# A change to a kernel

A Trainium2 kernel in raw Bass. Each change is traced through the code before it is run; then its result is given, and at the end why.

## The inputs

From the reference program:

~~~python
D_MODEL = 1024
BATCH = 1
SEQ = 512
DEPTH = 2
DEC_BATCH = 8
DEC_SEQ = 4
PAST_LEN = 2048
PAGE_SIZE = 128
HEAD_DIM = 64
A_HEADS = 4
B_HEADS = 6
C_HEADS = 6
A_W = A_HEADS * HEAD_DIM
B_W = B_HEADS * HEAD_DIM
C_W = C_HEADS * HEAD_DIM
MIX_W = A_W + B_W + C_W
CHUNK = 128
PATTERNS = ((128, 1), (512, 4), (2048, 16))
MAX_WINDOW = 2048
QBLK = 128
ROT_DIM = HEAD_DIM // 4
ROPE_THETA = 500000.0
CONV_W = 4
DELTA_CHUNK = 64
N_GROUPS = 4
EXP_PER_GROUP = 8
N_EXPERTS = N_GROUPS * EXP_PER_GROUP
TOP_K = 2
D_EXPERT = 256
MOE_TOKEN_BLOCK = 1024
EPS = 1e-6
PROJ_SIZES = (A_W, A_W, B_W, B_W, B_W, C_W, C_W, C_W, C_W, C_HEADS, C_HEADS)
PROJ_W = 2 * A_W + 3 * B_W + 4 * C_W + 2 * C_HEADS
kernel_name = 'hymba_gmlp_dilated_gdn_hmoe_step'
_drawn_inputs = setup_inputs
def setup_inputs(seed: int = 0) -> dict:
    key = jax.random.key(seed)
    ks = jax.random.split(key, 24)
    f32 = jnp.float32
    win_rows = min(MAX_WINDOW, PAST_LEN)
    def nrm(k, shape, scale):
        return jax.random.normal(k, shape, f32) * scale
    dt = jnp.exp(jax.random.uniform(ks[13], (DEPTH, C_HEADS), f32, math.log(1e-3), math.log(1e-1)))
    return {
        'x_prompt': nrm(ks[0], (BATCH, SEQ, D_MODEL), 1.0),
        'x_sample': nrm(ks[1], (DEC_BATCH, DEC_SEQ, D_MODEL), 1.0),
        'cache_win_k': nrm(ks[2], (DEPTH, DEC_BATCH, win_rows, B_HEADS, HEAD_DIM), 1.0),
        'cache_win_v': nrm(ks[3], (DEPTH, DEC_BATCH, win_rows, B_HEADS, HEAD_DIM), 1.0),
        'state_conv': nrm(ks[4], (DEPTH, DEC_BATCH, CONV_W - 1, 3 * C_W), 1.0),
        'state_delta': nrm(ks[5], (DEPTH, DEC_BATCH, C_HEADS, HEAD_DIM, HEAD_DIM), 0.1),
        'norm1_g': 1.0 + nrm(ks[6], (DEPTH, D_MODEL), 0.1),
        'w_in': nrm(ks[7], (DEPTH, D_MODEL, PROJ_W), D_MODEL ** -0.5),
        'a_vnorm_g': 1.0 + nrm(ks[8], (DEPTH, A_W), 0.1),
        'a_ws': nrm(ks[9], (DEPTH, A_HEADS, CHUNK, CHUNK), CHUNK ** -0.5),
        'a_bs': 1.0 + nrm(ks[10], (DEPTH, A_HEADS, CHUNK), 0.1),
        'c_conv_w': nrm(ks[11], (DEPTH, CONV_W, 3 * C_W), 0.5),
        'c_a_log': jnp.log(jax.random.uniform(ks[12], (DEPTH, C_HEADS), f32, 1.0, 16.0)),
        'c_dt_bias': dt + jnp.log(-jnp.expm1(-dt)),
        'c_norm_g': 1.0 + nrm(ks[14], (DEPTH, HEAD_DIM), 0.1),
        'w_out': nrm(ks[15], (DEPTH, MIX_W, D_MODEL), MIX_W ** -0.5),
        'norm2_g': 1.0 + nrm(ks[16], (DEPTH, D_MODEL), 0.1),
        'w_group': nrm(ks[17], (DEPTH, D_MODEL, N_GROUPS), D_MODEL ** -0.5),
        'w_router': nrm(ks[18], (DEPTH, D_MODEL, N_EXPERTS), D_MODEL ** -0.5),
        'w1': nrm(ks[19], (DEPTH, N_EXPERTS, D_MODEL, D_EXPERT), D_MODEL ** -0.5),
        'w3': nrm(ks[20], (DEPTH, N_EXPERTS, D_MODEL, D_EXPERT), D_MODEL ** -0.5),
        'w2': nrm(ks[21], (DEPTH, N_EXPERTS, D_EXPERT, D_MODEL), D_EXPERT ** -0.5),
        'final_g': 1.0 + nrm(ks[22], (D_MODEL,), 0.1),
    }
def setup_inputs(seed=0):
    import zlib
    import numpy as np
    out = dict(_drawn_inputs(seed))
    spreads = {}
    factors = {}
    for name, (base, spread) in spreads.items():
        noise = np.random.default_rng([zlib.crc32(name.encode()), seed]).standard_normal(out[name].shape)
        drawn = base * np.exp(spread * noise) if base else spread * noise
        out[name] = __import__('jax').numpy.asarray(drawn.astype(out[name].dtype))
    for name, factor in factors.items():
        out[name] = (out[name] * factor).astype(out[name].dtype)
    return out
~~~

## The kernel

This version passes the check below. Parts that the changes do not touch are left out, as marked.

~~~python
from contextlib import ExitStack
import numpy as np
import concourse.bass as bass
from concourse import mybir
F32 = mybir.dt.float32
U32 = mybir.dt.uint32
I32 = mybir.dt.int32
ALU = mybir.AluOpType
ACT = mybir.ActivationFunctionType
AX = mybir.AxisListType.X
DEPTH, D, SEQ, DB, DS, PAST = 2, 1024, 512, 8, 4, 2048
NP, KT = SEQ // 128, D // 128
NT = NP + 1
NS = DB * DS
NTOK = SEQ + NS
HD, AH, BH, CH = 64, 4, 6, 6
AW, BW, CW = AH * HD, BH * HD, CH * HD
# ... lines 18 to 21 left out
NE, NG, DE, CAP = 32, 4, 256, 64
# ... lines 23 to 32 left out
SLOT = 6144
PLACES = 5
WIN = 2048
FAR = (WIN - 512) // (16 * 32)
def constants():
# ... lines 38 to 81 left out
    kd = np.concatenate([16 * (32 * j + i // 4) + i % 4 for j in range(FAR)])
    kr = np.concatenate([WIN - 512 + 4 * np.arange(128) + a for a in range(4)])
# ... lines 84 to 111 left out
STEPS = BH * NP
OUT_ORDER = [NP] + list(range(NP))
BATCHES = (slice(0, NT - 2), slice(NT - 2, NT))
def place(t):
    return OUT_ORDER.index(t)
# ... lines 117 to 122 stand in the diff
    if n < 6:
        name, g = ("bq", "bk")[n % 2], n // 2
# ... lines 125 to 129 left out
def schedule():
# ... lines 131 to 145 left out
    for t in range(NT):
        def side(point, t=t):
            for n in beside(t, point):
# ... lines 149 to 159 stand in the diff
            side(2)
            a += [("N4", t)]
            v += [("N4T", t)]
        v += [("M1", t)]
        if t < NP:
# ... lines 165 to 170 left out
            for m, b in enumerate((32, 64)):
                a += [("T", t, b), ("Y", t, b)]
# ... lines 173 to 181 stand in the diff
                v += [("wS", t, c), ("S", t, c), ("o", t, c)]
                side(12 + 2 * c)
        else:
# ... lines 185 to 192 stand in the diff
    v += [("oT", 0), ("ov", 1), ("oT", 1)]
    for t in range(NT):
# ... lines 195 to 210 left out
def build(nc, ins, outs, consts_at, h_rows, y_rows):
    c_dram = ins["consts"]
    ctx = ExitStack()
    with ctx:
        def sb(name, cols, dt=F32, rows=128):
# ... lines 216 to 221 left out
        ring = sb("ring", 3 * SLOT)
# ... lines 223 to 244 left out
        cut = Cut(small)
# ... lines 246 to 255 left out
        ex_cg = cut(60)
        l2 = cut(NT * 12).rearrange("p (t n) -> p t n", t=NT)
        o_ss = cut(NT * CH).rearrange("p (t n) -> p t n", t=NT)
# ... lines 259 to 261 left out
        cut = Cut(work)
        XW = 3 + SEQ + 7 * DB
# ... lines 264 to 272 left out
        cut = Cut(work)
# ... lines 274 to 281 left out
        N_, NT_, U_, T_, Y_, aT_, kb_, rw_, qd_, kd_, N2_, N2T_ = (c1(CW) for _ in range(12))
        Sp_ = state
        BIG_ = [work[0:2 * NS, at:at + DB * HD] for at in (3 * CW, 6 * CW, 6 * CW + DB * HD)]
        NN_, KD2_ = work[0:2 * NS, 11 * CW:11 * CW + 192], work[0:2 * NS, 11 * CW + 192:12 * CW]
        A32_, A64_, N4_, N4T_ = (c2(CW) for _ in range(4))
        S4_ = ring[:, 2 * SLOT:2 * SLOT + 3 * DB * HD]
# ... lines 288 to 294 stand in the diff
        probT = [c2(SEQ) for _ in range(2)]
        a_max, a_sum = c2(STEPS), c2(STEPS)
        O_ = c2(CW)
        cut = Cut(hT_raw)
# ... lines 299 to 302 left out
        qTs = [cut(NS) for _ in range(3)]
        kTs = [cut(NS) for _ in range(3)]
        prob = [cut(SEQ) for _ in range(2)]
        cut = Cut(qkv_raw)
        keys_d = [cut(384) for _ in range(4)]
        keys_r = [cut(512) for _ in range(4)]
        cut = Cut(work)
# ... lines 310 to 315 stand in the diff
        h2 = [cut(D) for _ in range(2)]
        rows_in = [proj_raw[0:CAP, 0:D], proj_raw[0:CAP, D:2 * D], proj_raw[CAP:128, 0:D]]
# ... lines 318 to 324 left out
        cut = Cut(qkv_raw)
# ... lines 326 to 386 left out
        class Signals:
            def __init__(self, L):
# ... lines 389 to 392 left out
                self.act_drained = signal("act_drained")
                self.vec_filled = signal("vec_filled")
                self.vec_drained = signal("vec_drained")
# ... lines 396 to 438 left out
        A_AT = {k: i for i, k in enumerate(a_jobs)}
        V_AT = {k: i for i, k in enumerate(v_jobs)}
# ... lines 441 to 447 left out
        def hd(ap, n=CH):
            return ap.rearrange("p (h n) -> p h n", h=n)
# ... lines 450 to 458 left out
        def win_cols(L, slot, at, c0, n, pitch=None, to=0):
            w = pitch or n
            src = layer_of(w_in, L).rearrange("(p k) n -> p k n", k=KT)[:, :, c0:c0 + n]
            dst = ring[:, slot * SLOT + at:slot * SLOT + at + KT * w].rearrange("p (k n) -> p k n", k=KT)
            return dst[:, :, to:to + n], src
        HOME = (0, 1, 2, 0, 1, 2, 0, 1, 3, 2, 0, 1, 2, 3, 0, 1)
        def load_list():
# ... lines 466 to 471 left out
            def cache(which, b0):
                def go(L, s):
                    r = []
                    for i in range(2):
                        src = layer_of(ins[which], L)[b0 + i].rearrange("n h d -> n (h d)")
# ... lines 477 to 494 left out
            for c in range(2):
                def go(L, s, c=c):
                    src = layer_of(w_out, L).rearrange("(k p) n -> p k n", p=128)[:, :, 512 * c:512 * c + 512]
# ... lines 498 to 670 left out
        def _(pool):
# ... lines 672 to 677 left out
            for L in range(DEPTH):
                s = of_layer[L]
                for ct in range(NCT):
                    pool.wait_ge(s.conv_in, ct + 1)
                    pool.tensor_copy(tail[:, ct, 0:3], cin[ct % 2][:, SEQ:SEQ + 3])
                    src = cin[ct % 2][:, 3 + SEQ:XW].rearrange("p (b n) -> p b n", b=DB)
# ... lines 684 to 723 left out
        def _(act):
            steps = [0]
            roots, asked = [0], [0]
            def get(label):
                act.wait_ge(s.act_filled, A_AT[label] + 1)
                return a_bank(A_AT[label])
            def root(ap):
                roots[0] += 1
                act.wait_ge(s.root_asked, roots[0])
                act.activation(ap, ap, ACT.Sqrt).then_inc(s.root_ready, 1)
            def enter(L):
                for t in range(NT + 1):
# ... lines 736 to 743 left out
                    if t >= 1:
# ... lines 745 to 747 left out
                        if L < DEPTH:
                            if u >= 2:
                                act.wait_ge(of_layer[L].vec_filled, V_AT[("norm1", u - 2, 1)] + 1)
# ... lines 751 to 753 left out
            for L in range(DEPTH):
# ... lines 755 to 758 left out
                act.activation(taps, bank[:, 0:NCT * 28].rearrange("p (c n) -> p c n", c=NCT), ACT.Copy).then_inc(s.act_drained, 1)
                for i in range(NCT + 1):
                    if i < NCT:
# ... lines 762 to 766 left out
                        if i % 3 == 0:
# ... lines 768 to 771 left out
                            out.then_inc(s.act_drained, 1)
                        bank = get(("convP", i))
                        act.activation(c[:, 3:3 + SEQ], bank[:, 0:SEQ], ACT.Copy).then_inc(s.act_drained, 1)
                        bank = get(("convS", i))
                        act.activation(seqs[:, :, 3:7], bank[:, 0:NS].rearrange("p (b n) -> p b n", b=DB), ACT.Copy).then_inc(s.act_drained, 1)
                        if i == 0:
                            act.wait_ge(s.act_drained, A_AT[("tapsT",)] + 1)
                        act.activation(seqs[:, :, 0:3], taps[:, i, 0:24].rearrange("p (b n) -> p b n", b=DB), ACT.Copy).then_inc(s.conv_in, 1)
                    if i >= 1:
                        j = i - 1
                        act.wait_ge(s.conv_done, j + 1)
                        if j >= 2:
                            act.wait_ge(s.vec_filled, V_AT[("qkvS", j - 2)] + 1)
                        a = acc[j % 2]
                        act.activation(sil[j % 2][:, 0:SEQ], a[:, 0:SEQ], ACT.Silu)
                        src = a[:, 3 + SEQ:XW].rearrange("p (b n) -> p b n", b=DB)[:, :, 0:DS]
                        act.activation(sil[j % 2][:, SEQ:NTOK].rearrange("p (b n) -> p b n", b=DB), src, ACT.Silu).then_inc(s.silu_done, 1)
# ... lines 789 to 803 left out
                for piece in "ABC":
                    for t in range(NT):
                        for j, (c, n) in enumerate(where[piece]):
# ... lines 807 to 809 left out
                            if t == NP:
# ... lines 811 to 813 left out
                                out.then_inc(s.act_drained, 1)
                                continue
                            act.activation(proj[0:ROWS[t], t, c:c + n], bank[0:ROWS[t], 0:n], ACT.Copy).then_inc(s.act_drained, 1)
                    if piece == "A":
                        delta_gates()
                act.wait_ge(s.act_drained, A_AT[("C", NT - 1, 1)] + 1)
                act.activation(proj[:, 0:NP, CZ:CZ + CW], proj[:, 0:NP, CZ:CZ + CW], ACT.Silu).then_inc(z_ready, 1)
                act.activation(proj[0:NS, NP, CZ:CZ + CW], proj[0:NS, NP, CZ:CZ + CW], ACT.Silu).then_inc(z_ready, 1)
                def side(t, point):
                    for n in beside(t, point):
                        if n < 6:
                            name, g = ("bq", "bk")[n % 2], n // 2
                            bank = get((name, g))
                            act.activation((qTb, kTb)[n % 2][g], bank[:, 0:SEQ], ACT.Copy).then_inc(s.act_drained, 1)
                            bank = get((name + "s", g))
                            act.activation((qTs, kTs)[n % 2][g], bank[:, 0:NS], ACT.Copy).then_inc(s.act_drained, 1)
                            continue
                        j = n - 7
                        if 0 <= j < STEPS:
                            keys = 128 * (j % NP + 1)
                            act.wait_ge(s.probs_asked, j + 1)
                            act.activation(prob[j % 2][:, 0:keys], prob[j % 2][:, 0:keys], ACT.Exp, bias=a_max[:, j:j + 1],
                                           accum_out=a_sum[:, j:j + 1]).then_inc(s.probs_ready, 1)
                        j = n - 8
                        if 0 <= j < STEPS:
                            keys = 128 * (j % NP + 1)
                            bank = get(("P", j))
# ... lines 841 to 846 stand in the diff
                    if t < NP:
                        act.activation(ex_cg[:, 0:24], bank[:, 0:24], ACT.Exp).then_inc(s.act_drained, 1)
                    else:
                        act.activation(ex_cg[0:r, 0:12], bank[0:r, 0:12], ACT.Exp)
                        act.activation(ex_cg[:, 12:60], bank[:, 12:60], ACT.Exp).then_inc(s.act_drained, 1)
                    for label, dst in (("D", E_), ("DT", ET_)):
                        bank = get((label, t))
                        act.activation(dst[0:r, 0:CH * w], bank[0:r, 0:CH * w], ACT.Exp).then_inc(s.act_drained, 1)
                    kq = KQ_[:, 0:6 * r].rearrange("p (g m n) -> p g m n", g=3, m=2)
# ... lines 856 to 861 stand in the diff
                    if t < NP:
                        side(t, 0)
                    out(("N2", t), N2_, CH * w)
                    if t < NP:
# ... lines 866 to 876 left out
                        for c in range(2):
                            bank = get(("wT", t, c))
                            act.activation(hd(ET_, 3)[:, :, 64 * c:64 * c + 64], hd(bank[:, 0:3 * 64], 3), ACT.Copy).then_inc(s.act_drained, 1)
# ... lines 880 to 893 stand in the diff
                            elif G == 1:
                                act.wait_ge(s.vec_filled, V_AT[(("sd", "sr")[i], 0)] + 1)
# ... lines 896 to 903 stand in the diff
                    for h in range(2):
                        bank = get(("mixT", t, h))
                        ks = mix_tiles(t, h)
                        act.activation(hT[:, ks[0]:ks[0] + len(ks), 128 * t:128 * t + ROWS[t]],
                                       bank[:, 0:len(ks) * ROWS[t]].rearrange("p (k n) -> p k n", k=len(ks)), ACT.Copy).then_inc(s.act_drained, 1)
# ... lines 909 to 914 left out
                for i, t in enumerate(OUT_ORDER):
                    r = ROWS[t]
                    act.wait_ge(s.vec_drained, V_AT[("out", 1, t)] + 1)
# ... lines 918 to 931 left out
                def hidden_out(e):
                    act.wait_ge(s.act_filled, A0 + 2 * e + 1)
                    act.activation(hidT[e % 2], a_bank(A0 + 2 * e)[:, 0:128], ACT.Copy).then_inc(s.act_drained, 1)
                def result_out(e):
                    act.wait_ge(s.act_filled, A0 + 2 * e + 2)
                    act.wait_ge(rows_stored[e % 3], L * (16 * per_buffer[e % 3]) + 16 * (e // 3) + 16)
                    act.activation(rows_out[e % 3], a_bank(A0 + 2 * e + 1)[:, :], ACT.Copy).then_inc(s.act_drained, 1)
# ... lines 939 to 947 left out
                with act.If(over > CAP):
                    with act.Fori(0, NE) as e:
                        for f in range(2):
                            act.wait_ge(s.fb_up, e * 2 + (f + 1))
# ... lines 952 to 958 stand in the diff
            LE, GT = (const("le"), const("gt")) if prompt else (const("le4"), const("gt4"))
            def each(label, lhs, rhs, n=w, of_heads=range(CH)):
# ... lines 961 to 988 left out
            after(("kT", t))
            after(("bT", t))
            kq = KQ_[:, 0:6 * r].rearrange("p (g m n) -> p g m n", g=3, m=2)
            def kTc(h, c):
# ... lines 993 to 998 stand in the diff
                for h in hs:
                    for c in chunks:
# ... lines 1001 to 1006 stand in the diff
            side(2)
            after(("N2", t))
            after(("N2T", t))
            if prompt:
                each(("N4", t), of(N2T_), of(N2_))
# ... lines 1012 to 1017 stand in the diff
                each(("N8", t), of(N4T_), of(N4_))
                each(("M2", t), of(N4_), of(U_))
                side(4)
                after(("M2", t))
                after(("N8", t))
# ... lines 1023 to 1041 left out
            bank, done = job(("qdT", t))
            for gg in range(3):
# ... lines 1044 to 1049 stand in the diff
                for ci, c in enumerate(chunks):
                    def state_of(h):
# ... lines 1052 to 1072 left out
                    side(12 + 2 * ci)
                    after(("S", t, ci))
# ... lines 1075 to 1092 stand in the diff
                mm = pe.matmul(bank[0:NS, 64 * h:64 * h + 64], aT_[0:NS, NS * h:NS * h + NS], N_[0:NS, 64 * h:64 * h + 64], start=True, stop=True)
            mm.then_inc(done, 1)
# ... lines 1095 to 1102 left out
        def _(pe):
            def job(label):
                if label in A_AT:
                    n = A_AT[label]
                    if n >= 4:
                        pe.wait_ge(s.act_drained, n - 3)
                    return a_bank(n), s.act_filled
                n = V_AT[label]
                if n >= 4:
                    pe.wait_ge(s.vec_drained, n - 3)
                return v_bank(n), s.vec_filled
            def after(label):
                if label in A_AT:
                    pe.wait_ge(s.act_drained, A_AT[label] + 1)
                else:
                    pe.wait_ge(s.vec_drained, V_AT[label] + 1)
            def arrived(L, n):
                pe.wait_ge(slot_full[HOME[n]], L * SLOT_TOTAL[HOME[n]] + full_at[n])
            def tr(out, in_, start=True):
                r = in_.shape[0]
                return pe.transpose(out, in_, ident[0:r, 0:r])
# ... lines 1124 to 1127 left out
            for L in range(DEPTH):
                s = of_layer[L]
                if L:
                    pe.wait_ge(of_layer[L - 1].act_drained, A0 + 2 * NE)
                    pe.wait_ge(of_layer[L - 1].vec_drained, V0 + 2 * NE)
# ... lines 1133 to 1156 left out
                for i in range(NCT + 2):
                    if i < NCT:
# ... lines 1159 to 1171 left out
                        tr(bank[:, 0:NS], conv_rows[:, 128 * i:128 * i + 128]).then_inc(done, 1)
                    if i >= 2:
# ... lines 1174 to 1180 left out
                        tr(bank[0:NS, 0:128], sil[j % 2][:, SEQ:NTOK]).then_inc(done, 1)
# ... lines 1182 to 1187 left out
                def spatial_gating():
# ... lines 1189 to 1202 left out
                    pe.matmul(bank[0:NS, 128:128 + AH], const("rep4"), bias_p[0:DS, :], start=True, stop=True).then_inc(done, 1)
# ... lines 1204 to 1231 left out
                def side(t, point):
                    for n in beside(t, point):
                        if n < 6:
                            name, g, c = ("bq", "bk")[n % 2], n // 2, (BQ, BK)[n % 2]
                            bank, done = job((name, g))
                            for u in range(NP):
                                mm = tr(bank[:, 128 * u:128 * u + 128], proj[:, u, c + 128 * g:c + 128 * g + 128])
                            mm.then_inc(done, 1)
                            bank, done = job((name + "s", g))
                            tr(bank[:, 0:NS], proj[0:NS, NP, c + 128 * g:c + 128 * g + 128]).then_inc(done, 1)
                            continue
                        j = n - 8
                        if 0 <= j < STEPS:
                            pe.wait_ge(s.probs_ready, j + 1)
                            bank, done = job(("P", j))
                            for b in range(j % NP + 1):
                                mm = tr(bank[:, 128 * b:128 * b + 128], prob[j % 2][:, 128 * b:128 * b + 128])
                            mm.then_inc(done, 1)
                        j = n - 9
                        if 0 <= j < STEPS:
                            h, u = divmod(j, NP)
                            after(("P", j))
                            bank, done = job(("O", j))
                            for b in range(u + 1):
                                mm = pe.matmul(bank[:, 0:64], probT[j % 2][:, 128 * b:128 * b + 128],
                                               proj[:, b, BV + 64 * h:BV + 64 * h + 64], start=b == 0, stop=b == u)
                            mm.then_inc(done, 1)
                        j = n - 6
                        if j < STEPS:
                            h, u = divmod(j, NP)
                            p0_, g = 64 * (h % 2), h // 2
                            if j == 0:
                                after(("bks", 2))
# ... lines 1265 to 1288 stand in the diff
                        if G == 0:
                            pe.wait_ge(s.qblk_ready, 1)
                        for label in ("sd", "sr", "sn"):
                            score[label] = job((label, G))[0]
                    for b in range(4):
                        rhs = keys_d[b] if name == "sd" else keys_r[b]
                        mm = pe.matmul(score[name][32 * b:32 * b + 32, 0:rhs.shape[1]], qblk[:, 4 * G + b, g, :], rhs, start=g == 0, stop=g == 2)
                    mm.then_inc(s.vec_filled if g == 2 else s.keys_used, 1)
                def probs_across(G):
# ... lines 1298 to 1307 left out
                    tr(bank[0:NS, 0:128], sprob[G][:, 896:928]).then_inc(done, 1)
                def values(G):
# ... lines 1310 to 1314 left out
                    for j in (0, 1, 2, 4, 5, 6, 7, 8):
                        for b in range(4):
                            dst = bank[32 * b:32 * b + 32, 0:BW]
# ... lines 1318 to 1325 left out
                def own_across(G):
                    after(("ov", G))
                    bank, done = job(("oT", G))
                    for g in range(3):
                        mm = pe.matmul(bank[:, 16 * g:16 * g + 16], own[G][:, 128 * g:128 * g + 128], const("token16"), start=True, stop=True)
                    mm.then_inc(done, 1)
# ... lines 1332 to 1342 stand in the diff
                        for b in range(4):
                            mm = pe.matmul(score["sn"][32 * b:32 * b + 32, 0:NS], qblk[:, 4 * G + b, g, :], kTs[g],
                                           start=g == 0, stop=g == 2)
                    mm.then_inc(s.vec_filled, 1)
                    if G == 0:
                        keys_across(1, "kd", 0)
# ... lines 1349 to 1391 left out
                def ranked(g):
# ... lines 1393 to 1396 left out
                    dst = bank[:, 0:NE * n].rearrange("p (t n) -> p t n", n=NE)
# ... lines 1398 to 1505 left out
        def delta_names(t):
            r, w = ROWS[t], (64 if t < NP else NS)
            prompt = t < NP
# ... lines 1509 to 1511 left out
        def delta_prepare(dve, s, t, then):
            r, w, prompt, masks, q, k, v, ew = delta_names(t)
# ... lines 1514 to 1516 left out
            dve.tensor_tensor(hd(kb_[0:r]), hd(k), bt, ALU.mult).then_inc(s.delta_in, 1)
        def decay_prepare(dve, s, t, then):
# ... lines 1519 to 1523 left out
            dve.tensor_tensor(hd(N2_[0:r, 0:ew]), mid(gtc, CH), gb, ALU.mult).then_inc(s.delta_in, 1)
            dve.tensor_tensor(hd(N2T_[0:r, 0:ew]), mid(lec, CH), gb, ALU.mult).then_inc(s.delta_in, 1)
# ... lines 1526 to 1549 left out
        def delta_vec(dve, s, t, then, get, kept, side):
            r, w, prompt, (gtc, lec, idc, nlow, nup), q, k, v, ew = delta_names(t)
            dve.wait_ge(s.delta_in, 3 * t + 3)
            dve.wait_ge(s.act_drained, A_AT[("cg", t)] + 1)
            dve.tensor_tensor(hd(rw_[0:r]), hd(kb_[0:r]), inner(ex_cg[0:r, 0:CH], 64), ALU.mult)
            dve.tensor_tensor(hd(qd_[0:r]), hd(q), inner(ex_cg[0:r, 0:CH], 64), ALU.mult)
            dve.tensor_tensor(hd(kd_[0:r]), hd(k), inner(ex_cg[0:r, CH:2 * CH], 64), ALU.mult).then_inc(s.delta_w, 1)
# ... lines 1557 to 1561 left out
            dve.wait_ge(s.act_drained, A_AT[("DT", t)] + 1)
# ... lines 1563 to 1576 left out
            dve.tensor_tensor(hd(U_[0:r, 0:ew]), hd(NT_[0:r, 0:ew]), mid(idc, CH), ALU.add)
            A = hd(T_[0:r, 0:ew])
            if prompt:
                kept(dve.tensor_tensor(T_[0:r, 0:ew], low[0:r, 0:ew], E_[0:r, 0:ew], ALU.mult))
            else:
                dve.sem_inc(s.vec_drained, 1)
# ... lines 1583 to 1588 stand in the diff
            def more(label, op=ALU.add):
                bank = get(label)
                kept(dve.tensor_tensor(U_[0:r, 0:ew], U_[0:r, 0:ew], bank[0:r, 0:ew], op), label)
            copy(("N2T", t), N2T_[0:r, 0:ew])
            dve.tensor_tensor(hd(aT_[0:r, 0:ew]), hd(aT_[0:r, 0:ew]), mid(lec, CH), ALU.mult)
# ... lines 1594 to 1621 left out
            if prompt:
                copy(("qdT", t), KQ_[:, 0:CW])
                side(10)
                for ci in range(2):
# ... lines 1626 to 1630 left out
                    for hh in range(2):
                        p = slice(64 * hh, 64 * hh + 64)
                        ins = dve.tensor_tensor(hd(state[p, :])[:, hh::2, :], hd(Sg_[p, :])[:, hh::2, :], hd(bank[p, 0:CW])[:, hh::2, :], ALU.add)
                    kept(ins, ("S", t, ci))
                    bank = get(("o", t, ci))
                    kept(dve.tensor_copy(O_[c, :], bank[c, 0:CW]))
# ... lines 1637 to 1650 stand in the diff
                    ins = dve.tensor_tensor(NN_[NS * m:NS * m + NS].rearrange("p (g v) -> p g v", g=3), one[0], one[1], ALU.subtract)
                then(ins)
                dve.tensor_tensor(N_[0:NS, :], E_[0:NS, :], bank[0:NS, 0:CW], ALU.subtract).then_inc(s.delta_state, 1)
                for g in range(3):
                    dve.tensor_tensor(BIG_[g].rearrange("p (b v) -> p b v", b=DB), mid(NN_[:, 64 * g:64 * g + 64], DB),
# ... lines 1656 to 1667 left out
                dve.wait_ge(s.vec_drained, V_AT[("S4", 2)] + 1)
# ... lines 1669 to 1749 left out
        def _(dve):
            counted = [0]
            def then(ins):
                steps[0] += 1
                ins.then_inc(s.vec_step, 1)
                dve.wait_ge(s.vec_step, steps[0])
            def get(label):
                dve.wait_ge(s.vec_filled, V_AT[label] + 1)
                return v_bank(V_AT[label])
            def kept(ins, label=None):
                ins.then_inc(s.vec_drained, 1)
                if label is not None:
                    dve.wait_ge(s.vec_drained, V_AT[label] + 1)
# ... lines 1763 to 1798 left out
            for L in range(DEPTH):
# ... lines 1800 to 1897 left out
                dve.wait_ge(s.act_drained, A_AT[("B", NT - 1, 1)] + 1)
# ... lines 1899 to 1916 left out
                dve.wait_ge(s.act_drained, A_AT[("C", NT - 1, 1)] + 1)
                then(dve.memset(KZ_, 0.0))
                def side(t, point):
                    for n in beside(t, point):
                        j = n - 9
                        if 0 <= j < STEPS:
                            h, u = divmod(j, NP)
                            bank = get(("O", j))
                            dve.wait_ge(s.probs_ready, j + 1)
                            then(dve.reciprocal(a_sum[:, j:j + 1], a_sum[:, j:j + 1]))
                            kept(dve.tensor_scalar(proj[:, u, BQ + 64 * h:BQ + 64 * h + 64], bank[:, 0:64], a_sum[:, j:j + 1], None, ALU.mult))
                        j = n - 6
                        if 0 <= j < STEPS:
                            u = j % NP
                            keys = 128 * (u + 1)
                            if j >= 2:
                                dve.wait_ge(s.act_filled, A_AT[("P", j - 2)] + 1)
                            bank = get(("S", j))
                            kept(dve.tensor_tensor_reduce(prob[j % 2][:, 0:keys], bank[:, 0:keys], const("pmask")[:, 384 - 128 * u:512],
                                                          SCALE, -3e38, ALU.add, ALU.max, a_max[:, j:j + 1]), ("S", j))
                            dve.tensor_scalar(a_max[:, j:j + 1], a_max[:, j:j + 1], -1.0, None, ALU.mult).then_inc(s.probs_asked, 1)
# ... lines 1938 to 1941 left out
                def own_heads(G):
                    bank = get(("ov", G))
                    kept(dve.tensor_tensor(hd(own[G]), hd(bank[:, 0:BW]), inner(const("ownhead"), HD), ALU.mult))
                def own_columns(G):
                    bank = get(("oT", G))
# ... lines 1947 to 1959 stand in the diff
                        bank = get((name, G))
                        mask = const("smask")[:, c:c + cols] if i < 2 else const("smask")[:, 896 + 32 * G:928 + 32 * G]
                        kept(dve.tensor_tensor_reduce(sprob[G][:, c:c + cols], bank[:, 0:cols], mask, SCALE, -3e38, ALU.add, ALU.max,
# ... lines 1963 to 1976 left out
                dve.wait_ge(s.vec_drained, V_AT[("oT", 1)] + 1)
# ... lines 1978 to 2007 left out
                for i, t in enumerate(OUT_ORDER):
                    if i == NT - 1:
                        dve.wait_ge(s.vec_drained, V_AT[("logit", OUT_ORDER[i - 2])] + 1)
# ... lines 2011 to 2028 left out
                dve.wait_ge(s.vec_drained, V_AT[("logit", OUT_ORDER[NT - 1])] + 1)
# ... lines 2030 to 2033 left out
                for e in range(NE):
                    dve.wait_ge(s.vec_filled, V0 + 2 * e + 1)
                    dve.tensor_tensor(rowsT[e % 2].rearrange("p (k n) -> p k n", k=KT),
                                      v_bank(V0 + 2 * e)[:, :].rearrange("p (k n) -> p k n", k=KT), inner(g2, CAP), ALU.mult).then_inc(s.vec_drained, 1)
                    dve.wait_ge(s.act_gated, e + 1)
                    dve.tensor_tensor(hid[e % 2], gate_act[e % 2], v_bank(V0 + 2 * e + 1)[:, 128:256], ALU.mult).then_inc(s.vec_drained, 1)
# ... lines 2040 to 2076 left out
    ins = {k[3:]: nc.dram_tensor(k, a.shape, F32, kind="ExternalInput").ap() for k, a in arrays.items()}
# ... lines 2078 to 2083 left out
~~~

## The check

Each version is built for the chip and then run in the instruction-level simulator with its race detector on. The run must end, and the outputs must be finite and agree with the reference within bounds. A version can fail by a data race, a semaphore race, a deadlock, NaN or inf, wrong values, a read of memory that it has not written, or a refusal by the build. The simulator fills memory that was never written with NaN and refuses most reads of bytes that still belong to an earlier tile.

## Change 1, to the kernel above

~~~diff
--- before.py
+++ after.py
@@ -117,6 +117,7 @@
 NSIDE = 6 + STEPS + 3
 SIDE_AT = [(t, point) for t in range(NP) for point in (0, 2, 3, 4, 5, 6, 8, 10, 12) if t == NP - 1 or point != 4]
 assert len(SIDE_AT) == NSIDE
+FIRST_KEYS = ([("kd", 0)], [("kd", 1)], [("kd", 2), ("kd", 3)], [("kr", 0), ("kr", 1)], [("kr", 2)], [("kr", 3)])
 def beside(t, point):
     return [n for n in range(NSIDE) if SIDE_AT[n] == (t, point)]
 def side_jobs(n):
@@ -149,11 +150,16 @@
                 jobs = side_jobs(n)
                 a.extend(jobs[0])
                 v.extend(jobs[1])
+        def first_keys(point, t=t):
+            if t == NP:
+                a.extend((name, 0, b, 0) for name, b in FIRST_KEYS[point])
         a += [("cg", t), ("D", t), ("DT", t), ("qT", t), ("bT", t)]
         v += [("kT", t)]
         if t < NP:
             side(0)
+        first_keys(0)
         v += [("AA", t), ("AT0", t), ("AT1", t)]
+        first_keys(1)
         a += [("N2", t)]
         v += [("N2T", t)]
         if t < NP:
@@ -173,9 +179,13 @@
                 side(6 + 2 * m)
                 v += [("X", t, b)]
                 side(7 + 2 * m)
+        first_keys(2)
         v += [("u", t)]
         a += [("wT", t, c) for c in range(2 if t < NP else 1)]
         v += [("qdT", t)]
+        first_keys(3)
+        first_keys(4)
+        first_keys(5)
         if t < NP:
             side(10)
             for c in range(2):
@@ -185,8 +195,9 @@
             v += [("wS4",), ("wST",), ("o4",)] + [("S4", g) for g in range(3)]
     for G in range(2):
         for g in range(3):
-            a += [("kd", G, b, g) for b in range(4)]
-            a += [("kr", G, b, g) for b in range(4)]
+            if (G, g) != (0, 0):
+                a += [("kd", G, b, g) for b in range(4)]
+                a += [("kr", G, b, g) for b in range(4)]
         v += [("sd", G), ("sr", G), ("sn", G)]
         v += [("ov", 0)] if G else []
         v += [("pd", G), ("pr", G), ("pn", G)]
@@ -288,7 +299,7 @@
         E_, ET_ = (c2(CW) for _ in range(2))
         KZ_ = c2(CH * 128).rearrange("p (h n) -> p h n", h=CH)
         KQ_ = c2(2 * CW)
-        WS_ = KQ_[:, 192:384]
+        WS_ = KQ_[0:64, 0:CW]
         dec2_ = KQ_[:, 384:384 + 3 * DB].rearrange("p (g b) -> p g b", g=3)
         Sg_ = c2(CW)
         gt4_ = c2(CH * DB)
@@ -310,6 +321,7 @@
         sprob = [cut(928) for _ in range(2)]
         spd, spr, spn = [cut(512), prob[0]], [cut(512), prob[1]], [cut(128), cut(128)]
         own = [b[:, 0:BW] for b in spd]
+        cut(192)
         qblk = cut(DB * 3 * 32).rearrange("p (b g n) -> p b g n", b=DB, g=3)
         o4T = cut(3 * NS).rearrange("p (g n) -> p g n", g=3)
         cut = Cut(proj_raw)
@@ -841,6 +853,11 @@
                             if j >= 2:
                                 act.wait_ge(s.vec_filled, V_AT[("O", j - 2)] + 1)
                             act.activation(probT[j % 2][:, 0:keys], bank[:, 0:keys], ACT.Copy).then_inc(s.act_drained, 1)
+                def first_keys(point):
+                    for name, b in FIRST_KEYS[point]:
+                        bank = get((name, 0, b, 0))
+                        dst, cols = (keys_d[b], 384) if name == "kd" else (keys_r[b], 512)
+                        act.activation(dst, bank[:, 0:cols], ACT.Copy).then_inc(s.act_drained, 1)
                 for t in range(NT):
                     r, w = ROWS[t], (64 if t < NP else NS)
                     bank = get(("cg", t))
@@ -856,6 +873,9 @@
                     for label, m in (("qT", 1), ("bT", 0)):
                         bank = get((label, t))
                         act.activation(kq[:, :, m, :], hd(bank[:, 0:3 * r], 3), ACT.Copy).then_inc(s.act_drained, 1)
+                    if t == NP:
+                        first_keys(0)
+                        first_keys(1)
                     def out(label, dst, n=CW, rr=r):
                         bank = get(label)
                         act.activation(dst[0:rr, 0:n], bank[0:rr, 0:n], ACT.Copy).then_inc(s.act_drained, 1)
@@ -880,14 +900,22 @@
                         for point in (10, 12, 14):
                             side(t, point)
                     else:
+                        first_keys(2)
                         bank = get(("wT", t, 0))
-                        act.activation(ET_[:, 0:192].rearrange("p (g n) -> p g n", g=3)[:, :, 0:NS],
-                                       bank[:, 0:3 * NS].rearrange("p (g n) -> p g n", g=3), ACT.Copy).then_inc(s.act_drained, 1)
+                        for hh in range(2):
+                            p = slice(64 * hh, 64 * hh + 64)
+                            ins = act.activation(hd(ET_[p], 3)[:, :, 64 * hh:64 * hh + NS], hd(bank[p, 0:3 * NS], 3), ACT.Copy)
+                        ins.then_inc(s.act_drained, 1)
+                        for point in (3, 4, 5):
+                            first_keys(point)
                 act.wait_ge(s.vec_drained, V_AT[("S4", 2)] + 1)
                 for g in range(3):
                     act.dma_start(layer_of(outs["delta_sample"], L)[:, 2 * g:2 * g + 2].rearrange("b h k v -> (h k) b v"), state_tile(g)).then_inc(state_stored, 16)
                 for G in range(2):
                     for g in range(3):
+                        if (G, g) == (0, 0):
+                            root(o_ss)
+                            continue
                         for i, (name, dst, cols) in enumerate((("kd", keys_d, 384), ("kr", keys_r, 512))):
                             if g >= 1:
                                 act.wait_ge(s.keys_used, 4 * G + 2 * (g - 1) + i + 1)
@@ -896,8 +924,6 @@
                             for b in range(4):
                                 bank = get((name, G, b, g))
                                 act.activation(dst[b], bank[:, 0:cols], ACT.Copy).then_inc(s.act_drained, 1)
-                                if (G, g, i, b) == (0, 0, 0, 2):
-                                    root(o_ss)
                     act.wait_ge(s.sprob_asked, G + 1)
                     act.activation(sprob[G], sprob[G], ACT.Exp, bias=s_max[:, 4:5], accum_out=s_sum[:, 0:1]).then_inc(s.sprob_got, 1)
                 for t in range(NT):
@@ -952,7 +978,7 @@
                             act.activation(fb_act[:, f, 0:SEQ], psum[2 * f][:, :], ACT.Silu)
                             act.activation(fb_act[:, f, SEQ:NTOK], psum[4 + f][:, 0:NS], ACT.Silu).then_inc(s.fb_silu, 1)
             enter(DEPTH)
-        def delta_tile(pe, s, t, job, after, tr, side):
+        def delta_tile(pe, s, t, job, after, tr, side, keys):
             r, w = ROWS[t], (64 if t < NP else NS)
             chunks = [0, 64] if t < NP else [0]
             prompt = t < NP
@@ -993,6 +1019,7 @@
                 return KZ_[:, h, c:c + w]
             def kqc(h, c, m):
                 return kq[:, h // 2, m, c:c + w]
+            keys(0)
             each(("AA", t), lambda h, c: kqc(h, c, 0), kTc)
             for i, hs in enumerate((range(0, 4), range(4, 6))):
                 bank, done = job((f"AT{i}", t))
@@ -1001,6 +1028,7 @@
                         mm = pe.matmul(bank[c:c + w, 2 * w * (h - hs[0]):2 * w * (h - hs[0] + 1)].rearrange("p (m n) -> p m n", m=2),
                                        kTc(h, c), kqc(h, c, slice(0, 2)), start=True, stop=True)
                 mm.then_inc(done, 1)
+            keys(1)
             pe.wait_ge(s.delta_w, 2 * t + 2)
             each(("N2", t), of(NT_), of(N_))
             each(("N2T", t), of(N_), of(NT_))
@@ -1012,6 +1040,7 @@
                 each(("N4T", t), of(N2_), of(N2T_))
             each(("M1", t), of(N2_), of(U_))
             side(3)
+            keys(2)
             after(("M1", t))
             if prompt:
                 after(("N4", t))
@@ -1044,6 +1073,7 @@
                 mm = tr(bank[:, r * gg:r * gg + r], qd_[0:r, 128 * gg:128 * gg + 128])
             mm.then_inc(done, 1)
             side(10)
+            keys(3)
             after(("qdT", t))
             after(("wT", t, len(chunks) - 1))
             if prompt:
@@ -1075,18 +1105,19 @@
                 return
             pe.wait_ge(state_loaded, s.layer * 48 + 48)
             bank, done = job(("wS4",))
-            for h in range(CH):
-                p, g = 64 * (h % 2), h // 2
-                dst = bank[p:p + 64, 64 * g:64 * g + 64].rearrange("p (m b s) -> p m b s", m=2, b=DB)
-                src = ET_[p:p + 64, 64 * g:64 * g + 64].rearrange("p (m b s) -> p m b s", m=2, b=DB)
+            for g in range(3):
+                dst = bank[0:64, 128 * g:128 * g + 128].rearrange("p (m b s) -> p m b s", m=4, b=DB)
+                src = ET_[:, 128 * g:128 * g + 128].rearrange("p (m b s) -> p m b s", m=4, b=DB)
                 for b in range(DB):
-                    mm = pe.matmul(dst[:, :, b, :], S4_[p:p + 64, 512 * g + 64 * b:512 * g + 64 * b + 64], src[:, :, b, :], start=True, stop=True)
+                    mm = pe.matmul(dst[:, :, b, :], S4_[:, 512 * g + 64 * b:512 * g + 64 * b + 64], src[:, :, b, :], start=True, stop=True)
             mm.then_inc(done, 1)
+            keys(4)
             after(("wS4",))
             bank, done = job(("wST",))
-            for g in range(3):
-                mm = tr(bank[0:64, 128 * g:128 * g + 128], WS_[:, 64 * g:64 * g + 64])
+            for h in range(CH):
+                mm = tr(bank[0:64, 64 * h:64 * h + 64], WS_[:, 64 * h:64 * h + 64])
             mm.then_inc(done, 1)
+            keys(5)
             pe.wait_ge(s.delta_state, 1)
             bank, done = job(("o4",))
             for h in range(CH):
@@ -1265,24 +1296,30 @@
                             bank, done = job(("S", j))
                             pe.matmul(bank[:, 0:128 * (u + 1)], qTb[g][p0_:p0_ + 64, 128 * u:128 * u + 128],
                                       kTb[g][p0_:p0_ + 64, 0:128 * (u + 1)], start=True, stop=True).then_inc(done, 1)
-                for t in range(NT):
-                    delta_tile(pe, s, t, job, after, tr, lambda point, t=t: side(t, point) if t < NP else None)
                 def cached(n, b):
                     if HOME[n] == 3 and b % 2:
                         return lambda j: aside_rows[1][:, j // 2, BW * (j % 2):BW * (j % 2) + BW]
                     base = HOME[n] * SLOT + 3072 * (b % 2)
                     room = aside_rows[0] if HOME[n] == 3 else ring[:, base:base + 3072].rearrange("p (j n) -> p j n", j=8)
                     return lambda j: room[:, j, :]
+                def key_across(G, name, g, b):
+                    n = 6 + 2 * G + b // 2
+                    if (name, g, b % 2) == ("kd", 0, 0):
+                        arrived(L, n)
+                    kk = cached(n, b)
+                    bank, done = job((name, G, b, g))
+                    for j in range(FAR if name == "kd" else 4):
+                        mm = tr(bank[:, 128 * j:128 * j + 128], kk(j if name == "kd" else 4 + j)[:, 128 * g:128 * g + 128])
+                    mm.then_inc(done, 1)
                 def keys_across(G, name, g):
                     for b in range(4):
-                        n = 6 + 2 * G + b // 2
-                        if (name, g, b % 2) == ("kd", 0, 0):
-                            arrived(L, n)
-                        kk = cached(n, b)
-                        bank, done = job((name, G, b, g))
-                        for j in range(FAR if name == "kd" else 4):
-                            mm = tr(bank[:, 128 * j:128 * j + 128], kk(j if name == "kd" else 4 + j)[:, 128 * g:128 * g + 128])
-                        mm.then_inc(done, 1)
+                        key_across(G, name, g, b)
+                def first_keys(point):
+                    for name, b in FIRST_KEYS[point]:
+                        key_across(0, name, 0, b)
+                for t in range(NT):
+                    delta_tile(pe, s, t, job, after, tr, lambda point, t=t: side(t, point) if t < NP else None,
+                               lambda point, t=t: first_keys(point) if t == NP else None)
                 def scores(G, score, name, g):
                     after(("kr" if name == "sr" else "kd", G, 3, g))
                     if (name, g) == ("sd", 0):
@@ -1332,11 +1369,11 @@
                 for G in range(2):
                     score = {}
                     for g in range(3):
-                        if (G, g) != (1, 0):
+                        if g >= 1:
                             keys_across(G, "kd", g)
-                        if g >= 1:
                             scores(G, score, "sr", g - 1)
-                        keys_across(G, "kr", g)
+                        if (G, g) != (0, 0):
+                            keys_across(G, "kr", g)
                         scores(G, score, "sd", g)
                     scores(G, score, "sr", 2)
                     for g in range(3):
@@ -1583,6 +1620,8 @@
             for i, (h0, h1, pair) in enumerate(parts):
                 e = hd(ET_[0:r, 0:ew])[:, h0:h1, :]
                 kept(dve.tensor_tensor(hd(aT_[0:r, 0:ew])[:, h0:h1, :], pair[:, :, 1, :], e, ALU.mult))
+            if not prompt:
+                dve.memset(ET_, 0.0)
             def copy(label, dst):
                 bank = get(label)
                 kept(dve.tensor_copy(dst, bank[0:dst.shape[0], 0:dst.shape[1]]), label)
@@ -1637,14 +1676,23 @@
                     side(12 + 2 * ci)
             else:
                 bank = get(("qdT", t))
-                kept(dve.tensor_copy(ET_[:, 0:192].rearrange("p (g n) -> p g n", g=3)[:, :, NS:2 * NS],
-                                     bank[:, 0:3 * NS].rearrange("p (g n) -> p g n", g=3)))
+                for hh in range(2):
+                    p = slice(64 * hh, 64 * hh + 64)
+                    ins = dve.tensor_copy(hd(ET_[p], 3)[:, :, 64 * hh + NS:64 * hh + 2 * NS], hd(bank[p, 0:3 * NS], 3))
+                kept(ins)
                 for m in range(2):
                     dve.tensor_copy(KD2_[NS * m:NS * m + NS, :].rearrange("p (g v) -> p g v", g=3),
                                     kd_[0:NS, :].rearrange("p (g m v) -> p g m v", g=3, m=2)[:, :, m, :])
                     dve.tensor_copy(dec2_[64 * m:64 * m + 64], ex_cg[64 * m:64 * m + 64, 12:60].rearrange("p (g m b) -> p g m b", g=3, m=2)[:, :, m, :])
+                then(dve.memset(qblk, 0.0))
+                dve.wait_ge(s.act_drained, A_AT[("bks", 2)] + 1)
+                for h in range(BH):
+                    p = 64 * (h % 2)
+                    ins = dve.tensor_copy(qblk[p:p + 64, :, h // 2, DS * h:DS * h + DS],
+                                          qTs[h // 2][p:p + 64, :].rearrange("p (b s) -> p b s", b=DB))
+                ins.then_inc(s.qblk_ready, 1)
                 bank = get(("wS4",))
-                kept(dve.tensor_copy(WS_, bank[:, 0:192]))
+                kept(dve.tensor_copy(WS_, bank[0:64, 0:CW]))
                 bank = get(("wST",))
                 for m in range(2):
                     one = [x.rearrange("p (g m v) -> p g m v", g=3, m=2)[:, :, m, :] for x in (E_[0:NS], bank[0:NS, 0:CW])]
@@ -1947,13 +1995,6 @@
                     kept(dve.tensor_copy(o4T[:, :, 16 * G:16 * G + 16], bank[:, 0:48].rearrange("p (g n) -> p g n", g=3)))
                 for G in range(2):
                     if G == 0:
-                        then(dve.memset(qblk, 0.0))
-                        dve.wait_ge(s.act_drained, A_AT[("bks", 2)] + 1)
-                        for h in range(BH):
-                            p = 64 * (h % 2)
-                            ins = dve.tensor_copy(qblk[p:p + 64, :, h // 2, DS * h:DS * h + DS],
-                                                  qTs[h // 2][p:p + 64, :].rearrange("p (b s) -> p b s", b=DB))
-                        ins.then_inc(s.qblk_ready, 1)
                         gated(dve, s, NP, then)
                         heads_normed(dve, s, then, inv_root)
                     for i, (name, c, cols) in enumerate((("sd", 0, 384), ("sr", 384, 512), ("sn", 896, 32))):
~~~

### Trace

1. The hunks, in order.
- `FIRST_KEYS`: six groups covering the eight labels kd 0..3 and kr 0..3 of G=0, g=0.
- `schedule`: these A jobs move into tile NP; the later G/g loop omits (0,0).
- `WS_` becomes `KQ_[0:64, 0:CW]`.
- `cut(192)` before `qblk` in `work`.
- ACT: `first_keys`, the wT copy in two halves into `ET_`, `root(o_ss)` placed at (0,0).
- PE: `keys(0..5)` calls, wS4 contracting over 128 partitions, six wST transposes, `key_across` split out, new loop guards.
- DVE: memset of `ET_`, qdT copy in halves, `qblk` built inside tile NP, `WS_` copy of 64 x 384; the old qblk block is removed.

2. A-job order in tile NP. Call cg index i. The schedule gives cg i, D i+1, DT i+2, qT i+3, bT i+4, kd0 i+5, kd1 i+6, N2 i+7, kd2 i+8, kd3 i+9, wT i+10, kr0 i+11, kr1 i+12, kr2 i+13, kr3 i+14.
PE: `keys(0)` before AA, `keys(1)` after AT1 and before N2, `keys(2)` after M1, then wT and qdT, `keys(3)` after qdT, `keys(4)` after wS4, `keys(5)` after wST. This is the same order.
ACT: kd0 and kd1 after qT/bT, then N2, `first_keys(2)`, wT, then points 3, 4, 5. The three orders agree.

3. Can the four-bank wait close a cycle? `pe.wait_ge(s.act_drained, n - 3)` asks that job n-4 is drained. kd0 needs D, kd3 needs kd0, wT needs kd1, kr0 needs N2, kr3 needs wT. Each is drained by ACT, which waits only for `act_filled` of jobs that PE has already issued. No key job waits on the vector engine. No cycle appears in these lines.

4. After the tiles. In PE (0,0) does only `scores(0,"sd",0)`. Then g=1 does kd, sr 0, kr, sd 1. For (1,0), `if g >= 1` skips kd, which `keys_across(1, "kd", 0)` at the end of G=0 still issues, and kr runs since (1,0) is not (0,0). The schedule keeps kd then kr there.
ACT at (0,1) waits `keys_used` for 0+0+0+1 = 1, met by the g=0 sd score, and 2 for kr, met by the sr 0 score. The labels and counts match, so the total of A jobs is unchanged.

5. The root. ACT waits `S4` 2, starts the output DMA, then `root(o_ss)`, which waits for `root_asked`. DVE reaches `gated` and `heads_normed` after tile NP without needing anything ACT would do later in the printed lines. One request and one answer remain, in the same relative place among the roots. No hang follows.

6. Do the key buffers overwrite live q, k, v? `keys_d` takes columns 0..1535 of `qkv_raw`, `keys_r` 1536..3583. If the raw tensor is stored token tile by token tile, as `proj[.., t, ..]` is, one tile is 1152 columns and tile NP begins at 4608. That declaration is left out. Tiles 0..3 must then be finished. Before `keys(0)`, PE does `after(("kT", t))` for NP, so by the vector job count DVE has drained `("o",3,1)`, whose inputs needed every q, k, v read of tile 3. The engine that prepares the operands is covered by `dve.wait_ge(s.delta_in, 3 * t + 3)`. ACT writes only after `act_filled` from that PE work. The overlap is ordered.

7. Do the cached rows arrive and are they the right bytes? b=0,1 use load 6, b=2,3 load 7; HOME is 0 and 1, while `S4_` lies in slot 2. `arrived(L, n)` is called at kd 0 and kd 2, before each first read; the kr jobs follow both. What gates the issue of loads 6 and 7 is left out; nothing printed ties them to the end of the delta tiles.

8. `ET_` memset. DVE waits for DT of NP, reads `ET_` in the `parts` loop, then clears all 128 x 384. Could PE still read tile 3's wT there? DVE consumed AT banks of NP, which PE filled after those reads, and the Trainium skill's tensor page says matmuls start and complete in program order. The preceding DVE read is a write-after-read on one queue; the VectorE page states ACT/DVE queues are strict FIFO and the next op starts after the pipe drains. Its warning about missing visibility is for reads after writes, not this.
The `N2T` copy after the memset signals `vec_drained`, PE waits `after(("N2T", t))`, and wT comes later, so ACT's write to `ET_` follows the clear. DVE's own qdT copies follow the labelled wait on that copy.

9. Values of wS4. `hd(ET_[p], 3)` has pitch 128. Head hh fills rows 64hh..64hh+63, columns 128g+64hh+0..31 with w and +32..63 with qd; the rest is zero. `(m b s)` with m=4, b=8, s=4 makes 128 columns. `S4_[:, 512g+64b ...]` contracts 128 rows, but the zeros leave only the right head. For g=0,b=0; g=1,b=4; g=2,b=7 the output columns are 128g+32m+4b+s. Together they write 64 x 384, inside one 512-column bank. DVE copies exactly that.
wST takes head h's 64 x 64 block: rows 0..31 are w, 32..63 qd, columns 64h+v. The old 128-column transposes gave the same arrangement, which `bank[0:NS, 0:CW]` reads.

10. `WS_` against `KQ_`. It now covers `kq` (columns 0..191 for r=32). AA and AT are the printed readers and precede wS4 on PE; DVE writes after `get(("wS4",))`. `dec2_` begins at 384, and `WS_` ends at 384. No overlap.

11. `qblk` offset. In `work`: sprob 0..1855, spd 1856..2367, spr 2368..2879, spn 2880..3135, pad to 3327, qblk 3328..4095, o4T 4096..4191. `BIG_[2]` is 2816..3327 (6*384+512 to +1024), so the pad is exactly enough. Taking the twelve CW buffers from column 0, as the `BIG_` and `NN_` multiples of CW indicate, qblk covers the tail of `qd_` (3072..3455), `kd_` (3456..3839) and part of `N2_` (3840..).
`qd_` is read by the qdT transposes, already filled. `N2_` is read by M1, earlier on PE. `kd_` is read by the two `KD2_` copies before the memset on the same FIFO queue. `NN_` starts at 4224 and `KD2_` at 4416, `aT_` ends at 2304. No live operand is hit.

12. `qblk` contents. `then(dve.memset(...))` waits, then `bks` 2 (drained in the prompt tiles) guards `qTs`. Six copies follow, the last raising `qblk_ready`; PE waits for 1 at its first sd score. `gated` now runs after qblk is written, as before; its scratch is left out, but relative to the old placement only 3904..4095 is newly occupied, within `N2_`, whose head was already covered.

13. Names. ACT now assigns `ins`, which is local to its whole body and hides the dictionary of inputs there. No printed ACT line reads `ins[...]`; outputs use `outs`. Some ACT lines are left out, so this remains a small open point. `keys`, `first_keys` and `key_across` are defined before use.

14. Weighing. No printed line yields a fault. The riskiest access is the early build of `qblk` over `qd_`, `kd_` and `N2_`; it closes by `get(("qdT", t))`, the preceding `KD2_` copies and `cut(192)`. The next is the key copies over `qkv_raw`, closed by `after(("kT", t))`. The forecast is a pass, with the unseen load gates and the `ins` name as the remaining doubt.

Verdict before the run: it passes the check (chance of passing: 80 in 100).

### Result

The version failed with a data race.

~~~text
RaceCondition: Single-core race (core 0)
WRITE(ring) without proper synchronization with prior op READ(ring) which is DVE instruction #490, but this WRITE is only synchronized with DVE instructions through #488.
Prior Instruction I-13543 : DVE TensorTensor out=[dt.float32@work_set+1920:[[4608, 32], [1, 128]]] in=[dt.float32@bank5_set+32:[[512, 32], [64, 4], [1, 32]], dt.float32@ring_set+14208:[[18432, 32], [1, 128]]] op=AluOpType.mult  update:S[vec_drained_0]++1
Current Instruction I-13545 : DVE Memset out=[dt.float32@ring_set+14208:[[18432, 128], [1, 384]]] mode=Const constant=0 
~~~

## Trying a fix

The memset of `ET_`, I-13545, writes 384 columns from ring+14208. I-13543 reads 128 columns from there, four heads of 32, and writes work+1920, which is `aT_`: it is the AT0 product. The memset is synchronized only through DVE #488, not this #490. Both calls of `kept` in the `parts` loop carry no label, so DVE never waits; step 8's queue-order argument does not supply the ordering. The added `dve.memset(ET_, 0.0)` sets this off. A repair must wait until AT1 is drained, which covers AT0 too; doing so beside the memset leaves prompt tiles alone. The same slip follows: `dve.memset(qblk, 0.0)` writes work columns 3328..4095 over `kd_` at 3456..3839, just read by the unsignalled `KD2_` copies. Waiting on the subsequent `dec2_` copy orders those reads.

~~~diff
--- before.py
+++ after.py
@@ -1622,4 +1622,5 @@
                 kept(dve.tensor_tensor(hd(aT_[0:r, 0:ew])[:, h0:h1, :], pair[:, :, 1, :], e, ALU.mult))
             if not prompt:
+                dve.wait_ge(s.vec_drained, V_AT[("AT1", t)] + 1)
                 dve.memset(ET_, 0.0)
             def copy(label, dst):
@@ -1684,5 +1685,5 @@
                     dve.tensor_copy(KD2_[NS * m:NS * m + NS, :].rearrange("p (g v) -> p g v", g=3),
                                     kd_[0:NS, :].rearrange("p (g m v) -> p g m v", g=3, m=2)[:, :, m, :])
-                    dve.tensor_copy(dec2_[64 * m:64 * m + 64], ex_cg[64 * m:64 * m + 64, 12:60].rearrange("p (g m b) -> p g m b", g=3, m=2)[:, :, m, :])
+                    then(dve.tensor_copy(dec2_[64 * m:64 * m + 64], ex_cg[64 * m:64 * m + 64, 12:60].rearrange("p (g m b) -> p g m b", g=3, m=2)[:, :, m, :]))
                 then(dve.memset(qblk, 0.0))
                 dve.wait_ge(s.act_drained, A_AT[("bks", 2)] + 1)
~~~

AT1's drain count includes AA, AT0 and AT1, all issued before the wait, so the memset follows both reads of `ET_` and no cycle arises. Each `then` adds one `vec_step` increment and its matching wait, placing the `KD2_` reads before the `qblk` memset. No job or drain count changes and no space is added. The remaining risk is an overlap or load gate in left-out lines that the first race hid; a pass is more likely than not. Chance of passing: 82 in 100.

The patched version passed the check.

The run confirms that the two hunks together satisfy the check; the patched version was not run on a chip. The patch cures the reported fault, since the memset now follows both reads of `ET_`. No run had the AT1 wait without the waits at `dec2_`, so that hunk is not proven necessary. Its wait at m=0 is more order than needed: the one at m=1 covers both `KD2_` reads. The patch keeps the whole change.

## Why change 1 failed

The deciding rule comes from the message: on the vector engine a write after another compute instruction's read of the same bytes still needs a wait or an explicit drain that the checker can follow.

In the passing kernel no vector memset stood there. The vector write to `ET_` was the `qdT` copy, after labelled copies such as `copy(("N2T", t), ...)` that wait on `vec_drained` past AT1.

A chip's harm is not settled: the TensorE page states strict FIFO for this queue, yet the VectorE page says an op that is not held starts before the pipe has emptied; it measures stale reads after writes, not this pair.

The trace in hindsight. Step 8 visited the exact place and closed it wrongly: "ACT/DVE queues are strict FIFO and the next op starts after the pipe drains". That assumed issue order suffices. It also named the wrong source: the strict-FIFO statement stands on the TensorE page, and the VectorE page has only the drain. The VectorE page also says "A next op that is not held starts earlier", and under its model the memset, with no inputs and an output starting in quadrant 0 like its predecessor, is not held. The code showed the discipline: `kept` waits only with a label.

Step 11 made the same error, closing the `qblk` memset over `kd_` with "on the same FIFO queue". That is likely a second race of the same kind. The failing version stopped before showing it. Step 14's "No printed line yields a fault" rested on these two closings and falls with them. The offsets in step 11 and the job order in steps 2 and 3 recount correctly.

To carry over. When a change adds a write, a memset for example, over bytes that a compute instruction of the vector engine has just read, or moves a written buffer over them, look for a wait or an explicit drain that covers that read; queue order there does not satisfy this race check, and an unlabelled `kept` supplies none.
